# A change to a kernel

A Trainium2 kernel in raw Bass. Each change is traced through the code before it is run; then its result is given, and at the end why.

## The inputs

From the reference program:

~~~python
D_MODEL = 1024
BATCH = 1
SEQ = 256
DEPTH = 2
N_MIXERS = 2
N_META = 16
D_FF = 2816
CONV_WIDTH = 3
HEAD_DIM = 64
V_DIM = 2 * HEAD_DIM
N_HEADS = D_MODEL // (2 * HEAD_DIM)
ROT_DIM = HEAD_DIM // 4
ROPE_THETA = 500000.0
Q_BLOCK = 128
FRONT_PAD = Q_BLOCK - N_META
N_CONV_LAYERS = (DEPTH + N_MIXERS - 1) // N_MIXERS
N_ATTN_LAYERS = DEPTH // N_MIXERS
NORM_EPS = 1e-6
SUBLN_EPS = 1e-5
NEG_INF = -1e30
DEPTH_2 = 1
HEAD_DIM_2 = 128
DSA_HEADS = 4
MOBA_HEADS = 4
IDX_HEADS = 8
IDX_DIM = 64
DSA_TOPK_MAX = 256
MOBA_BLOCK = 256
MOBA_TOPK = 3
D_FF_2 = -(-8 * D_MODEL // 768) * 256
ROPE_THETA_2 = 10000.0
EPS = 1e-6
NEG = -1e30
DSA_Q_BLOCK = 128
MOBA_Q_BLOCK = 32
DSA_W = DSA_HEADS * HEAD_DIM_2
MOBA_W = MOBA_HEADS * HEAD_DIM_2
IN_SIZES = (DSA_W, DSA_W, DSA_W, IDX_HEADS * IDX_DIM, IDX_DIM, IDX_HEADS,
            MOBA_W, MOBA_W, MOBA_W, D_MODEL, D_MODEL)
IN_W = sum(IN_SIZES)
N_MOD = 6
_drawn_inputs = setup_inputs
def setup_inputs(seed=0):
    out = dict(first_inputs(seed))
    for name, value in second_inputs(seed + 1).items():
        if name != "x":
            out[name + "_2"] = value
    return out
def setup_inputs(seed=0):
    import zlib
    import numpy as np
    out = dict(_drawn_inputs(seed))
    spreads = {}
    factors = {'attn_subln_g': 4.648,
     'ln_ffn2': 3.121,
     'b_mod_2': 3.16,
     'g_mix_norm_2': 8.0,
     'g_ffn_norm_2': 6.875,
     'g_q_dsa_2': 8.0,
     'g_k_dsa_2': 8.0,
     'g_q_moba_2': 8.0,
     'g_k_moba_2': 8.0}
    for name, (base, spread) in spreads.items():
        noise = np.random.default_rng([zlib.crc32(name.encode()), seed]).standard_normal(out[name].shape)
        drawn = base * np.exp(spread * noise) if base else spread * noise
        out[name] = __import__('jax').numpy.asarray(drawn.astype(out[name].dtype))
    for name, factor in factors.items():
        out[name] = (out[name] * factor).astype(out[name].dtype)
    return out
~~~

## The kernel

This version passes the check below. Parts that the changes do not touch are left out, as marked.

~~~python
import math
from contextlib import ExitStack
import numpy as np
import concourse.bass as bass
from concourse import mybir
F32, F32R, BF16 = mybir.dt.float32, mybir.dt.float32r, mybir.dt.bfloat16
ACT = mybir.ActivationFunctionType
ALU = mybir.AluOpType
AX = mybir.AxisListType
P = 128
D = 1024
KT = D // P
SEQ, META = 256, 16
TOK = SEQ + META
FF = 2816
FT = FF // P
UNIT = 2048
RING = 4
GROUP = 4
# ... lines 20 to 26 left out
MOD_UNITS = 24
MOD_PARTS = 4
MOD_PER = MOD_UNITS // MOD_PARTS
# ... lines 30 to 41 left out
class Stage:
    def __init__(self, plan, name, units, tiles, tokens, k_outer, quad_banks=False, tail=False):
        self.name, self.units, self.tiles, self.T = name, units, tiles, tokens
        self.u0, self.t0 = plan["u"], plan["t"]
        self.tail = tail
# ... lines 47 to 49 left out
        self.quad = quad_banks
# ... lines 51 to 57 left out
        for n in range(units):
            if k_outer:
                last = n == units - 1
            elif name == "w_in":
                last = n % 2 == 0
            else:
                last = n % 2 == 1
# ... lines 65 to 72 left out
    def bank(self, t):
        return (t - self.t0) % 4 if self.quad else t % 8
def build(nc, w_units, mod_units, x_in, vectors, constants, tables2, out):
    ctx = ExitStack()
    with ctx:
# ... lines 78 to 82 left out
        stages = {}
        def stage(name, key, units, tiles, tokens, k_outer, quad=False):
            stages[key] = Stage(plan, name, units, tiles, tokens, k_outer, quad,
                                tail=k_outer and key not in ("br_dsa", "br_moba"))
# ... lines 87 to 151 left out
        w_hi = sb("w_hi", [P, RING, UNIT], F32R)
        w_lo = sb("w_lo", [P, RING, UNIT], F32R)
        h = sb("h", [P, KT, TOK])
        x_hi = sb("x_hi", [P, KT, TOK], F32R)
        x_lo = sb("x_lo", [P, KT, TOK], F32R)
        f = sb("f", [P, KT, TOK])
        pair_a = sb("pair_a", [P, 2, TOK])
# ... lines 159 to 163 left out
        sq = norm_part("sq", 0, [P, 2, TOK])
        sq_sum = norm_part("sq_sum", 8 * TOK, [P, TOK])
        std_col = norm_part("std_col", 12 * TOK, [P, 4])
# ... lines 167 to 178 left out
        eps = sb("eps", [P, 3])
# ... lines 180 to 183 left out
        mask = sb("mask", [P, TOK], BF16)
        ident_b = sb("ident_b", [P, P], BF16)
# ... lines 186 to 188 left out
        ones, ident = con[:, C_ONES:C_ONES + P], con[:, C_IDENT:C_IDENT + P]
        rot1, rot2, rot_i = (con[:, c:c + P] for c in (C_ROT1, C_ROT2, C_ROTI))
        cos1, sin1 = con[:, C_COS1:C_COS1 + TOK], con[:, C_SIN1:C_SIN1 + TOK]
        ps = ctx.enter_context(nc.psum_tensor("ps", [P, 8, 512], F32))
# ... lines 193 to 196 left out
        S = {n: sem(n) for n in (
            "hi_ready", "lo_ready", "weights_used", "tile_done", "tile_evicted",
            "x_hi_ready", "x_ready", "act_in_ready", "a_hi_ready", "a_ready", "silu_done",
            "sq_ready", "sq_used", "sumsq_ready", "stats_done", "std_ready", "rstd_columns", "rstd_spread", "rstd_kept", "f_ready",
            "h_ready", "full_ready", "head_columns", "head_spread",
            "silu_c_ready", "mod_used", "mod_psum", "mod_evicted", "lam_in", "lam_sums", "lam_exp",
# ... lines 203 to 207 left out
        class Count:
            def __init__(self):
                self.n = {}
            def up(self, name, k=1):
                self.n[name] = self.n.get(name, 0) + k
                return self.n[name]
            def now(self, name):
                return self.n.get(name, 0)
# ... lines 216 to 221 left out
        def _(sp):
# ... lines 223 to 226 left out
            with sp.Fori(1, n_units // RING) as i:
                for s in range(RING):
                    sp.wait_ge(S["lo_ready"], RING * i + (s - RING + 1))
                    sp.dma_start(raw[:, s, :], w_units[RING * i + s]).then_inc(raw_loaded[s], 16)
            sp.wait_ge(out_stored, 16 * KT)
        @block.gpsimd
        def _(gp):
# ... lines 234 to 244 left out
        @block.tensor
        def _(pe):
            c = Count()
            def three_pass(dst, slot, col, hi, lo, start, stop):
                wh, wl = w_hi[:, slot, col:col + P], w_lo[:, slot, col:col + P]
# ... lines 250 to 255 stand in the diff
                    if st.after_tail:
                        return
                    if st.first_fresh:
                        n = st.evicted(st.t0)
                pe.wait_ge(S["tile_evicted"], n + shift)
            def group(st, g, xs, i=0, x_base=None, bank_busy=None, between=None):
                for half in range(2):
                    u = st.u0 + 2 * g + half + (1 if st.name == "w_in" else 0)
# ... lines 264 to 272 stand in the diff
                                if bank_busy is not None:
                                    bank_busy(m)
                            ins = three_pass(ps[:, st.bank(t), 0:st.T], u % RING, (kk * GROUP + m) * P,
                                             xs[0][:, k, 0:st.T], xs[1][:, k, 0:st.T], k == 0, k == KT - 1)
                            if k == KT - 1:
                                ins.then_inc(S["tile_done"], 1)
                        if between is not None:
                            for job in between.get(k, ()):
# ... lines 281 to 290 left out
            def k_outer(st, xs, a_base, done=(), done_units=0, busy=None):
                for n in range(st.units):
                    u = st.u0 + n
                    pe.wait_ge(S["lo_ready"], u + 1)
                    last = n == st.units - 1
# ... lines 296 to 300 left out
                    for kk, m in order:
# ... lines 302 to 304 left out
                        if k == 0:
                            wait_bank(st, st.t0 + m)
# ... lines 307 to 310 left out
                        if k == 2 * st.units - 1:
                            ins.then_inc(S["tile_done"], 1)
                    if not last:
                        ins.then_inc(S["weights_used"], 1)
            def starts(T):
                return [0, P] if T == 2 * P else [0, P, T - P]
            def column_sums(T, bank):
                pe.wait_ge(S["sumsq_ready"], c.up("sumsq_ready"))
                for n, at_token in enumerate(starts(T)):
# ... lines 320 to 346 stand in the diff
                if m in (None, 3):
                    pe.wait_ge(S["rstd_kept"], c.now("rstd_kept"))
            def lambda_sums():
                pe.wait_ge(S["lam_in"], 1)
                pe.matmul(ps[:, 7, 0:2], ones, lam[:, 0:2], start=True, stop=True).then_inc(S["lam_sums"], 1)
# ... lines 352 to 358 stand in the diff
                group(st, 0, (x_hi, x_lo), x_base=x_base, between=between)
            def first_groups(st, x_base, part=None):
                bank = side_bank(st)
                group_0(st, x_base, part)
                spread(st.T, bank)
                c.up("rstd_kept")
                group(st, 1, (x_hi, x_lo), bank_busy=lambda m: wait_side(part, m))
            def gate_up(n, x_base, part=None, deferred=True):
                st = stages["up", n]
                if deferred:
                    first_groups(st, x_base, part)
                else:
                    group(st, 0, (x_hi, x_lo), x_base=x_base)
                    group(st, 1, (x_hi, x_lo), bank_busy=lambda m: wait_side(part, m))
                with pe.Fori(0, 4) as i:
                    group(st, 2, (x_hi, x_lo), i)
                    group(st, 3, (x_hi, x_lo), i)
                group(st, 10, (x_hi, x_lo))
# ... lines 377 to 396 stand in the diff
                    if n:
                        pe.wait_ge(S[name], n)
            def turn(g, w):
                at_token = (0, META, META + P)[w]
                bank7_free()
                pe.wait_ge(S["tile_evicted"], qkv.evicted(qkv.t0 + GROUP * (V_GROUP[g] + 1)))
                for m in range(4):
                    ins = pe.transpose(ps[:, 7, m * P:(m + 1) * P], v1_T[:, m, at_token:at_token + P], ident)
                ins.then_inc(S["turned"], 1)
                c.up("turned")
            def rot(g, m, bank=7):
                if bank == 7:
                    bank7_free()
                else:
                    pe.wait_ge(S["probs_ready"], 2 * c.now("scored"))
                pe.wait_ge(S["tile_evicted"], qkv.evicted(qkv.t0 + GROUP * (QK_GROUP[g] + 1)))
# ... lines 413 to 471 left out
            xs = (x_hi, x_lo)
# ... lines 473 to 514 left out
            attn_out = stages["attn_out"]
# ... lines 516 to 519 left out
            pe.wait_ge(S["tile_evicted"], attn_out.evicted(attn_out.t0))
# ... lines 521 to 533 left out
            early_slab(2)
            early_slab(3)
            subln_spread(0)
            subln_spread(1, bank=6)
            pe.wait_ge(S["o_evicted"], 16)
# ... lines 539 to 551 stand in the diff
                for k in range(KT):
                    pe.wait_ge(S["x_ready"], X0["w_in"] + k + 1)
                    for m in range(2):
                        if k == 0:
                            wait_bank(w_in, w_in.t0 + m)
                        ins = three_pass(ps[:, m, 0:SEQ], u % RING, (k * 2 + m) * P, x_hi[:, k, 0:SEQ],
                                         x_lo[:, k, 0:SEQ], k == 0, k == KT - 1)
                        if k == KT - 1:
                            ins.then_inc(S["tile_done"], 2)
# ... lines 561 to 566 left out
            def key_and_weights():
                pe.wait_ge(S["mod_evicted"], 4)
                bank7_free()
                pe.wait_ge(S["tile_evicted"], w_in.evicted(w_in.t0 + GROUP))
# ... lines 571 to 582 left out
            def idx_scores(r):
# ... lines 584 to 588 left out
                for b, i in enumerate(heads):
                    rows = slice(64 * (i % 2), 64 * (i % 2) + 64)
                    col = b // 2 * n
# ... lines 592 to 611 left out
            def scores2(s):
# ... lines 613 to 615 left out
                bias = sel[:, qt, 0:n] if which == 0 else mask[:, TOK - P:TOK]
# ... lines 617 to 628 left out
            def turn_p2(s):
# ... lines 630 to 632 left out
                for comp in range(2):
                    for kt in range(n):
                        col = (comp * n + kt) * P
# ... lines 636 to 674 left out
            group(w_in, 8, xs, between={
                0: [lambda: scores2(4)],
                2: [lambda: scores2(5), lambda: turn_p2(4)], 3: [lambda: values2(4)],
                4: [lambda: scores2(6), lambda: turn_p2(5)], 5: [lambda: values2(5)],
                6: [lambda: scores2(7), lambda: turn_p2(6)], 7: [lambda: values2(6)]})
            group(w_in, 9, xs, between={1: [lambda: turn_p2(7)], 2: [lambda: values2(7)]})
            group(w_in, 10, xs)
            bank7_free()
# ... lines 683 to 689 stand in the diff
        def _(dve):
            c = Count()
            nxt = [0]
            def chain(ins):
                ins.then_inc(S["vec_chain"], 1)
                dve.wait_ge(S["vec_chain"], c.up("vec_chain"))
            def low_part(u, i=0):
# ... lines 697 to 721 stand in the diff
                st = stages["up", n]
                T, t, e = st.T, st.t0 + GROUP * g, E0["up", n] + g
                b = t % 8
                gate, up = pair_a[:, :, 0:T], pair_b[:, :, 0:T]
                if A0["up", n] + g > 0:
                    dve.wait_ge(S["a_ready"], A0["up", n] + 2 * g + 4 * i)
                dve.wait_ge(S["tile_done"], t + 2 + 8 * i)
                if n < 4:
                    dve.tensor_tensor(gate, ps[:, b:b + 2, 0:T], bcast(rstd, T), ALU.mult).then_inc(S["tile_evicted"], 2)
                else:
                    dve.tensor_copy(gate, ps[:, b:b + 2, 0:T]).then_inc(S["tile_evicted"], 2)
                dve.wait_ge(S["tile_done"], t + 4 + 8 * i)
                if n < 4:
                    dve.tensor_tensor(up, ps[:, b + 2:b + 4, 0:T], bcast(rstd, T), ALU.mult).then_inc(S["tile_evicted"], 2)
# ... lines 736 to 739 left out
                dve.tensor_tensor(up, gate, up, ALU.mult).then_inc(S["act_in_ready"], 1)
# ... lines 741 to 759 left out
            def mod_part(part):
                for n in range(MOD_PER):
# ... lines 762 to 764 left out
                    elif n == 0:
                        dve.wait_ge(S["mod_psum"], part)
# ... lines 767 to 774 left out
            def mod_evict(part, bank):
                cols = slice(2 * MOD_PER * part, 2 * MOD_PER * (part + 1))
                dve.wait_ge(S["mod_psum"], part + 1)
                dve.tensor_tensor(mod[:, cols], ps[:, bank, 288:288 + 2 * MOD_PER],
                                  vec[:, V_BMOD + 2 * MOD_PER * part:V_BMOD + 2 * MOD_PER * (part + 1)],
                                  ALU.add).then_inc(S["mod_evicted"], 1)
            def down(n, mod_work=iter(())):
                st = stages["down", n]
                for n, u in enumerate(range(nxt[0], end_of(st) + 1)):
# ... lines 784 to 801 stand in the diff
                dve.reciprocal(r_col[:, 0:n], std_col[:, 0:n]).then_inc(S["rstd_columns"], 1)
                if between is not None:
                    between()
                dve.wait_ge(S["rstd_spread"], c.up("rstd_spread"))
# ... lines 806 to 818 stand in the diff
                mod_evict(part, 6)
                dve.wait_ge(S["mod_evicted"], MOD_PARTS)
                for w in range(2):
                    dve.tensor_scalar(gain2[:, 8 * w:8 * w + 8], mod[:, 8 + 24 * w:16 + 24 * w], 1.0, None, ALU.add)\
                       .then_inc(S["vec_chain"], 1)
                dve.wait_ge(S["vec_chain"], c.up("vec_chain", 2))
                for w in range(2):
                    chain(dve.tensor_tensor(gain2[:, 8 * w:8 * w + 8], gain2[:, 8 * w:8 * w + 8],
                                            vec[:, V_GMIX + 8 * w:V_GMIX + 8 * w + 8], ALU.mult))
            def update_and_prepare(T, off, gain, next_gain, shift, normed, nx, update=True, spread=None, part=None, src=None, between=None):
# ... lines 829 to 874 stand in the diff
                           .then_inc(S["vec_chain"], 1)
                        c.up("vec_chain")
                    k = m - 1
                    if 0 <= k < 8:
                        dve.wait_ge(S["vec_chain"], c.now("vec_chain") - (1 if m < 8 else 0))
                        dve.tensor_scalar(f[:, k, 0:T], f[:, k, 0:T], next_gain[:, k:k + 1], shift[:, k:k + 1],
                                          ALU.mult, ALU.add).then_inc(S["full_ready"], 1)
                    k = m - 2
                    if k >= 0:
                        dve.wait_ge(S["x_hi_ready"], c.up("x_hi_ready"))
                        dve.tensor_tensor(x_lo[:, k, 0:T], f[:, k, 0:T], x_hi[:, k, 0:T].bitcast(F32),
                                          ALU.subtract).then_inc(S["x_ready"], 1)
            def before_evictions(nx, deferred=True, part=None):
                split_to(nx.u0 + 4)
                if deferred:
                    root(nx.T, between=lambda: split_to(nx.u0 + 5))
                    dve.tensor_copy(rstd[:, 0:nx.T], ps[:, side_bank(nx), 0:nx.T]).then_inc(S["rstd_kept"], 1)
# ... lines 892 to 895 left out
            def ln(layer, which):
                at_col = V_LN + 8 * (6 * layer + which)
                return vec[:, at_col:at_col + 8]
            def side_bank(st):
                return 7 if st.quad else st.bank(st.t0 + 7)
# ... lines 901 to 908 left out
            update_and_prepare(TOK, 0, None, ln(0, 0), None, False, stages["up", 0], update=False,
                               between={5: lambda: split_to(1)})
# ... lines 911 to 923 left out
            conv = stages["conv_in"]
# ... lines 925 to 932 left out
                        dve.wait_ge(S["tile_done"], t + 2 + 2 * q)
# ... lines 934 to 954 left out
                        dve.wait_ge(S["tile_done"], t + 2 + 2 * q)
# ... lines 956 to 971 left out
            up2 = stages["up", 2]
# ... lines 973 to 976 left out
            qkv = stages["qkv"]
# ... lines 978 to 982 left out
                    dve.wait_ge(S["tile_done"], t + m + 2)
# ... lines 984 to 989 left out
            def maxima(n, scale):
                s = c.now("scored")
                c.up("scored")
                col = small[:, s % 4, :]
# ... lines 994 to 996 left out
            def factors():
                s = c.now("weights_ready")
                c.up("weights_ready")
                col = small[:, s % 4, :]
# ... lines 1001 to 1005 left out
            def combine(s):
                n = META + P * (s % 2 + 1)
                col = factors()
# ... lines 1009 to 1018 left out
                dve.tensor_tensor(x, x, cos1, ALU.mult).then_inc(S["vec_chain"], 1)
# ... lines 1020 to 1127 left out
            def rotation(dst, which, x, r=None):
# ... lines 1129 to 1132 left out
                else:
                    x, dst = x[:, 2 * r:2 * r + 2, :], dst[:, 2 * r:2 * r + 2, :]
# ... lines 1135 to 1142 left out
                dve.tensor_tensor(x, x, cos, ALU.mult).then_inc(S["vec_chain"], 1)
# ... lines 1144 to 1147 left out
            def idx_add(r):
# ... lines 1149 to 1151 left out
                src = (work1, work2)[r % 2][:, :, :].rearrange("p a n -> p (a n)")
# ... lines 1153 to 1180 left out
            def normalise(s):
                n = P * (s % 2 + 1)
                col = factors()
# ... lines 1184 to 1208 left out
            u0 = w_in.u0
            split_to(u0 + 4)
            dve.wait_ge(S["tile_done"], w_in.t0 + 4)
# ... lines 1212 to 1291 left out
            dsa, moba, w_out = stages["br_dsa"], stages["br_moba"], stages["w_out"]
# ... lines 1293 to 1296 left out
                dve.wait_ge(S["tile_done"], t + 2)
# ... lines 1298 to 1304 left out
                    dve.wait_ge(S["tile_done"], t + 2)
# ... lines 1306 to 1321 left out
            last = stages["down", 4]
            for m in range(8):
                dve.wait_ge(S["tile_done"], last.t0 + m + 1)
# ... lines 1325 to 1327 left out
        def _(act):
            c = Count()
            nxt = [0]
# ... lines 1331 to 1334 left out
                    act.wait_ge(S[name], n + (8 if name == "tile_done" else 2) * i)
                act.activation(w_hi[:, u % RING, :], raw[:, u % RING, :], ACT.Copy).then_inc(S["hi_ready"], 1)
            def split_to(u_end):
                while nxt[0] < min(u_end, n_units):
                    high_part(nxt[0])
                    nxt[0] += 1
            def gated(n, g, i=0):
# ... lines 1342 to 1344 left out
                act.activation(pair_a[:, :, 0:T], pair_a[:, :, 0:T], ACT.Silu).then_inc(S["silu_done"], 1)
# ... lines 1346 to 1348 left out
            def gate_up(n):
# ... lines 1350 to 1360 left out
                    high_part(u + 2, i)
                    high_part(u + 3, i)
                nxt[0] = st.u0 + 25
                gated(n, 10)
            def square(m, src, T):
# ... lines 1366 to 1391 stand in the diff
                        act.wait_ge(S["h_ready"], c.up("h_ready"))
                    if not full:
                        act.activation(x_hi[:, m, 0:T], h[:, m, off:off + T], ACT.Identity,
                                       scale=next_gain[:, m:m + 1]).then_inc(S["x_hi_ready"], 1)
# ... lines 1396 to 1404 stand in the diff
            def before_evictions(nx, bank):
                split_to(nx.u0 + 5)
                root(nx.T, bank)
            def ln(layer, which):
                at_col = V_LN + 8 * (6 * layer + which)
                return vec[:, at_col:at_col + 8]
            def side_bank(st):
                return 7 if st.quad else st.bank(st.t0 + 7)
            act.wait_ge(vectors_loaded, 16)
            act.wait_ge(h_loaded, 16)
            prepare(TOK, 0, ln(0, 0), False, None, update=False, split_after=3)
            split_to(3)
            act.wait_ge(S["lam_sums"], 1)
            act.activation(lam[:, 2:4], ps[:, 7, 0:2], ACT.Exp).then_inc(S["lam_exp"], 1)
            before_evictions(stages["up", 0], side_bank(stages["up", 0]))
# ... lines 1420 to 1426 stand in the diff
                if g >= 4:
                    for q, src in enumerate((pair_a, pair_b)):
                        k = 4 * (g - 4) + 2 * q
# ... lines 1430 to 1442 stand in the diff
                c.up("scored")
                col = small[:, s % 4, :]
                act.wait_ge(S["max_ready"], s + 1)
                if s:
                    act.wait_ge(S["weights_ready"], s)
                for comp in range(2):
                    act.activation(pair_a[:, comp, 0:n], ps[:, 4 + comp, 0:n], ACT.Exp, bias=col[:, 2 + comp:3 + comp],
                                   scale=scale, accum_out=col[:, 4 + comp:5 + comp]).then_inc(S["probs_ready"], 1)
# ... lines 1451 to 1457 left out
            def store_o(s):
                head, cols = s // 2, slice(P * (s % 2), P * (s % 2) + P)
                act.wait_ge(S["pv_done"], s + 1)
                act.activation(o1[:, head, cols], ps[:, 6, 3 * P:4 * P], ACT.Copy).then_inc(S["o_evicted"], 1)
# ... lines 1462 to 1469 left out
            def subln_std(half):
# ... lines 1471 to 1473 left out
                act.activation(head_col[:, 0:8], ps[:, 7, 0:8], ACT.Sqrt,
                               bias=eps[:, 1:2], scale=1.0 / P).then_inc(S["head_std"], 1)
# ... lines 1476 to 1479 left out
            def split():
# ... lines 1481 to 1538 left out
            for s in range(12, 16):
                store_p(s)
                if s < 15:
                    exps(s + 1)
                store_o(s)
# ... lines 1544 to 1553 stand in the diff
            def qk_std(n):
                act.wait_ge(S["head_sums"], 2 + n + 1)
                act.wait_ge(S["head_columns"], 2 + n)
                act.activation(head_col[:, 0:8], ps[:, 7, 0:8], ACT.Sqrt,
                               bias=eps[:, 0:1], scale=1.0 / P).then_inc(S["head_std"], 1)
            def relu(r):
# ... lines 1560 to 1562 left out
                dst = (work1, work2)[r % 2][:, :, :].rearrange("p (b a) n -> p b (a n)", b=2)
                act.activation(dst, ps[:, 4:6, :], ACT.Relu).then_inc(S["idx_relu"], 1)
            def store_v2(n):
                act.wait_ge(S["turned"], 6 + n + 1)
                act.activation((v_a, v_b)[n // 2][:, n % 2, :, :], ps[:, 7, :].rearrange("p (a n) -> p a n", a=4),
                               ACT.Copy).then_inc(S["v_stored"], 1)
# ... lines 1569 to 1575 left out
            def store_o2(s):
                head = 4 * (s // 4) + 2 * (s // 2 % 2)
                cols = slice(P * (s % 2), P * (s % 2) + P)
# ... lines 1579 to 1644 left out
            for k in range(4):
                act.wait_ge(S["tile_evicted"], w_in.evicted(w_in.t0 + GROUP * (k + 9)))
                act.activation(gates[:, 4 * k:4 * k + 4, :], gates[:, 4 * k:4 * k + 4, :], ACT.Sigmoid)\
                   .then_inc(S["gate_ready"], 1)
            dsa, moba = stages["br_dsa"], stages["br_moba"]
            split_to(end_of(dsa) + 3)
            split_to(end_of(moba) + 3)
            for m in range(0, 8, 2):
# ... lines 1653 to 1659 stand in the diff
            n_h = c.now("h_ready")
            for m in range(KT):
                act.wait_ge(S["h_ready"], n_h + m + 1)
                act.dma_start(out[:, m, :], h[:, m, META:TOK]).then_inc(out_stored, 16)
def _constants():
# ... lines 1665 to 1678 left out
    def table(tokens, dim, theta, block):
        half = dim // 2
# ... lines 1681 to 1692 left out
def _layout(a):
# ... lines 1694 to 1726 left out
    def columns(v):
        return v.reshape(-1, P).T
    cols = []
# ... lines 1730 to 1752 left out
~~~

## The check

Each version is built for the chip and then run in the instruction-level simulator with its race detector on. The run must end, and the outputs must be finite and agree with the reference within bounds. A version can fail by a data race, a semaphore race, a deadlock, NaN or inf, wrong values, a read of memory that it has not written, or a refusal by the build. The simulator fills memory that was never written with NaN and refuses most reads of bytes that still belong to an earlier tile.

## Change 1, to the kernel above

~~~diff
--- before.py
+++ after.py
@@ -250,6 +250,9 @@
                 pe.matmul(dst, wh, hi, start=start, stop=False)
                 pe.matmul(dst, wh, lo, start=False, stop=False)
                 return pe.matmul(dst, wl, hi, start=False, stop=stop)
+            def hi_passes(dst, slot, col, hi):
+                pe.matmul(dst, w_hi[:, slot, col:col + P], hi, start=True, stop=False)
+                pe.matmul(dst, w_lo[:, slot, col:col + P], hi, start=False, stop=False)
             def wait_bank(st, t, shift=0):
                 n = st.evicted(t - (3 if st.quad else 7))
                 if t < st.t0 + (4 if st.quad else 8):
@@ -264,9 +267,23 @@
                     pe.wait_ge(S["lo_ready"], u + 1 + 4 * i)
                     for kk in range(4):
                         k = 4 * half + kk
+                        hi_first = x_base is not None and k == 0 and st.u0 > 0
+                        if hi_first:
+                            pe.wait_ge(S["x_hi_ready"], x_base + 1)
+                            for m in range(GROUP):
+                                t = st.t0 + GROUP * g + m + (4 if st.name == "w_in" else 0)
+                                wait_bank(st, t, 8 * i)
+                                if bank_busy is not None:
+                                    bank_busy(m)
+                                hi_passes(ps[:, st.bank(t), 0:st.T], u % RING, m * P, xs[0][:, 0, 0:st.T])
                         if x_base is not None:
                             pe.wait_ge(S["x_ready"], x_base + k + 1)
-                        for m in range(GROUP):
+                        if hi_first:
+                            for m in range(GROUP):
+                                t = st.t0 + GROUP * g + m + (4 if st.name == "w_in" else 0)
+                                pe.matmul(ps[:, st.bank(t), 0:st.T], w_hi[:, u % RING, m * P:m * P + P],
+                                          xs[1][:, 0, 0:st.T], start=False, stop=False)
+                        for m in range(0 if not hi_first else GROUP, GROUP):
                             t = st.t0 + GROUP * g + m + (4 if st.name == "w_in" else 0)
                             if k == 0:
                                 wait_bank(st, t, 8 * i)
@@ -320,27 +337,47 @@
                     ins = pe.matmul(ps[:, bank, n:n + 1], sq_sum[:, at_token:at_token + P], ones[:, 0:1],
                                     start=True, stop=True)
                 ins.then_inc(S["stats_done"], 1)
+                c.up("sq_ready", KT)
+            def column_sums_split(T, bank):
+                pe.wait_ge(S["sumsq_ready"], c.up("sumsq_ready"))
+                for n, at_token in enumerate(starts(T)):
+                    pe.matmul(ps[:, bank + n, 0:1], sq_sum[:, at_token:at_token + P], ones[:, 0:1], start=True, stop=False)
+                pe.wait_ge(S["sq_ready"], c.up("sq_ready", KT))
+                for n, at_token in enumerate(starts(T)):
+                    ins = pe.matmul(ps[:, bank + n, 0:1], sq[:, 1, at_token:at_token + P], ones[:, 0:1],
+                                    start=False, stop=True)
+                ins.then_inc(S["stats_done"], 1)
+            def keep_busy(nx, n):
+                for _ in range(n):
+                    pe.matmul(ps[:, nx.bank(nx.t0), 0:TOK], ident_b[:, :], mask[:, :], start=True, stop=True)
             def spread(T, bank):
                 pe.wait_ge(S["rstd_columns"], c.up("rstd_columns"))
                 for n, at_token in enumerate(starts(T)):
                     ins = pe.matmul(ps[:, bank, at_token:at_token + P], r_col[:, n:n + 1].broadcast_to([P, P]), ident,
                                     start=True, stop=True)
                 ins.then_inc(S["rstd_spread"], 1)
-            def stats(T, bank, evict=True):
+            def stats(nx, evict=True, filler=13):
                 if evict:
-                    pe.wait_ge(S["f_ready"], c.up("f_ready", 8))
-                column_sums(T, bank)
-                spread(T, bank)
+                    pe.wait_ge(S["f_ready"], c.up("f_ready", 7))
+                column_sums_split(nx.T, sum_bank(nx))
+                keep_busy(nx, 5)
+                if evict:
+                    pe.wait_ge(S["f_ready"], c.up("f_ready"))
+                spread(nx.T, side_bank(nx))
+                keep_busy(nx, filler)
+            def sum_bank(st):
+                return 4 if st.quad else st.bank(st.t0 + 4)
             def side_bank(st):
                 return 7 if st.quad else st.bank(st.t0 + 7)
             def mod_bank(st):
                 return 6 if st.quad else st.bank(st.t0 + 6)
-            def mod_sums(part, bank):
+            def mod_sums(part, bank, columns):
                 pe.wait_ge(S["mod_used"], MOD_PER * (part + 1))
-                for n in range(2 * MOD_PER):
+                for n in columns:
                     ins = pe.matmul(ps[:, bank, 288 + n:289 + n], mod_acc[:, n // 2, (n % 2) * P:(n % 2) * P + P],
                                     ones[:, 0:1], start=True, stop=True)
-                ins.then_inc(S["mod_psum"], 1)
+                if columns[-1] == 2 * MOD_PER - 1:
+                    ins.then_inc(S["mod_psum"], 1)
             def wait_side(part, m=None):
                 if part is not None and m in (None, 2):
                     pe.wait_ge(S["mod_evicted"], part + 1)
@@ -352,7 +389,9 @@
             def group_0(st, x_base, part=None):
                 between = {KT - 2: [lambda: column_sums(st.T, side_bank(st))]}
                 if part is not None:
-                    between[3] = [lambda: mod_sums(part, mod_bank(st))]
+                    for k in range(6):
+                        job = (lambda columns: lambda: mod_sums(part, mod_bank(st), columns))(range(2 * k, 2 * k + 2))
+                        between[k] = [job] + between.get(k, [])
                 if st.u0 == 0:
                     between[5] = [lambda: lambda_sums()]
                     between[6] = [lambda: pe.wait_ge(S["lam_exp"], 1)] + between[6]
@@ -377,20 +416,20 @@
             gate_up(0, 0)
             k_outer(stages["down", 0], (a_hi, a_lo), A0["up", 0])
             conv = stages["conv_in"]
-            stats(TOK, side_bank(conv))
+            stats(conv)
             first_groups(conv, X0["conv_in"], 0)
             with pe.Fori(0, 2) as i:
                 group(conv, 2, (x_hi, x_lo), i)
                 group(conv, 3, (x_hi, x_lo), i)
             k_outer(stages["conv_out"], (a_hi, a_lo), A0["conv_in"])
-            stats(TOK, side_bank(stages["up", 1]))
+            stats(stages["up", 1])
             gate_up(1, X0["up", 1])
             k_outer(stages["down", 1], (a_hi, a_lo), A0["up", 1])
-            stats(TOK, side_bank(stages["up", 2]))
+            stats(stages["up", 2])
             gate_up(2, X0["up", 2], 1)
             k_outer(stages["down", 2], (a_hi, a_lo), A0["up", 2])
             qkv = stages["qkv"]
-            stats(TOK, 7)
+            stats(qkv)
             def bank7_free():
                 for name, n in (("v_stored", c.now("turned")), ("rotation_read", c.now("rotated")),
                                 ("head_std", c.now("head_sums")), ("act_in_ready", I0["qkv"] + c.now("head_spread"))):
@@ -539,13 +578,15 @@
             last_reads = {m: (lambda n: lambda: pe.wait_ge(S["act_in_ready"], I0["qkv"] + n))(n)
                           for m in range(8) for bank, n in ((7, 3), (6, 4)) if attn_out.bank(attn_out.t0 + m) == bank}
             k_outer(attn_out, a_in, A0["qkv"], done=early, done_units=2, busy=last_reads)
-            stats(SEQ, side_bank(stages["up", 3]))
+            stats(stages["up", 3])
             gate_up(3, X0["up", 3])
             k_outer(stages["down", 3], (a_hi, a_lo), A0["up", 3])
             w_in = stages["w_in"]
-            stats(SEQ, 7)
-            mod_sums(3, 6)
-            stats(SEQ, 7, evict=False)
+            stats(w_in, filler=0)
+            for n in range(0, 2 * MOD_PER, 2):
+                mod_sums(3, 6, range(n, n + 2))
+                keep_busy(w_in, 6)
+            stats(w_in, evict=False)
             def small_group():
                 u = w_in.u0
                 pe.wait_ge(S["lo_ready"], u + 1)
@@ -683,7 +724,7 @@
             k_outer(stages["br_dsa"], (o2_hi, o2_lo), A0["w_in"])
             k_outer(stages["br_moba"], (o2_hi[:, 4:8, :], o2_lo[:, 4:8, :]), A0["w_in"] + 4)
             k_outer(stages["w_out"], (z_hi, z_lo), A0["br"])
-            stats(SEQ, side_bank(stages["up", 4]), evict=False)
+            stats(stages["up", 4], evict=False)
             gate_up(4, X0["up", 4], deferred=False)
             k_outer(stages["down", 4], (a_hi, a_lo), A0["up", 4])
         @block.vector
@@ -697,25 +738,27 @@
                 dve.wait_ge(S["hi_ready"], u + 1 + 4 * i)
                 dve.tensor_tensor(w_lo[:, u % RING, :], raw[:, u % RING, :], w_hi[:, u % RING, :].bitcast(F32),
                                   ALU.subtract).then_inc(S["lo_ready"], 1)
-            halves = [0]
+            quarters = [0]
             def split_to(u_end):
                 while nxt[0] < min(u_end, n_units):
-                    if halves[0]:
-                        low_half()
+                    if quarters[0]:
+                        low_piece(4 - quarters[0])
                     else:
                         low_part(nxt[0])
                         nxt[0] += 1
-            def low_half():
-                u, half = nxt[0], halves[0]
-                halves[0] = 1 - half
-                cols = slice(half * UNIT // 2, (half + 1) * UNIT // 2)
-                if half == 0:
+            def low_piece(n):
+                u, first = nxt[0], quarters[0]
+                quarters[0] = (first + n) % 4
+                cols = slice(first * UNIT // 4, (first + n) * UNIT // 4)
+                if first == 0:
                     dve.wait_ge(S["hi_ready"], u + 1)
                 ins = dve.tensor_tensor(w_lo[:, u % RING, cols], raw[:, u % RING, cols],
                                         w_hi[:, u % RING, cols].bitcast(F32), ALU.subtract)
-                if half == 1:
+                if first + n == 4:
                     ins.then_inc(S["lo_ready"], 1)
                     nxt[0] += 1
+            def low_half():
+                low_piece(2 if quarters[0] % 2 == 0 else 1)
             def bcast(row, T, n=2):
                 return row[:, 0:T].unsqueeze(1).broadcast_to([P, n, T])
             def gated_eviction(n, g, i=0):
@@ -784,18 +827,18 @@
                     if n in (0, 1, 3, 4, 6, 7):
                         next(mod_work, None)
                     split_to(u + 1)
-            def add_square(m, T):
-                if m == 0:
+            def add_square(m, T, last=7):
+                if m == 0 or m > last:
                     return
                 dve.wait_ge(S["sq_ready"], c.now("sq_ready") + m + 1)
                 first = sq[:, 0, 0:T] if m == 1 else sq_sum[:, 0:T]
                 if m > 1:
                     dve.wait_ge(S["sq_used"], c.now("sq_used") + m - 1)
                 dve.tensor_tensor(sq_sum[:, 0:T], first, sq[:, m % 2, 0:T], ALU.add)\
-                   .then_inc(S["sq_used" if m < 7 else "sumsq_ready"], 1)
-            def squares_done():
+                   .then_inc(S["sq_used" if m < last else "sumsq_ready"], 1)
+            def squares_done(last=7):
                 c.up("sq_ready", 8)
-                c.up("sq_used", 6)
+                c.up("sq_used", last - 1)
             def root(T, between=None):
                 n = 2 if T == 2 * P else 3
                 dve.wait_ge(S["std_ready"], c.up("std_ready"))
@@ -806,13 +849,17 @@
             def tail(st, gain, nx, next_gain, shift=None, normed=True, part=None):
                 T = st.T
                 off = TOK - T
-                split_to(nx.u0 + 1)
+                split_to(nx.u0 + 2)
                 if normed:
                     for m in range(8):
-                        add_square(m, T)
-                    squares_done()
-                    low_half()
-                    root(T, between=lambda: low_half())
+                        dve.wait_ge(S["tile_done"], st.t0 + m + 1)
+                        dve.tensor_copy(f[:, m, 0:T], ps[:, st.bank(st.t0 + m), 0:T]).then_inc(S["f_ready"], 1)
+                        add_square(m, T, last=6)
+                    squares_done(last=6)
+                    c.up("f_ready", 8)
+                    low_piece(1)
+                    dve.wait_ge(S["f_ready"], c.now("f_ready"))
+                    root(T, between=lambda: low_piece(1))
                 update_and_prepare(T, off, gain, next_gain, shift, normed, nx, spread=ps[:, side_bank(nx), :], part=part,
                                    src=None if normed else st)
             def second_gains(part):
@@ -829,46 +876,45 @@
                 n_h = c.now("h_ready")
                 n_v = c.now("vec_chain")
                 deferred = shift is None
+                last = 7 if deferred else 6
                 for m in range(8 + 2):
+                    if update and m < 8 and normed:
+                        if m >= 2:
+                            dve.wait_ge(S["h_ready"], n_h + m - 1)
+                        dve.tensor_tensor(pair_a[:, m % 2, 0:T], f[:, m, 0:T], spread[:, 0:T], ALU.mult)\
+                           .then_inc(S["vec_chain"], 1)
+                        c.up("vec_chain")
+                    if m >= 2 and nx is not None:
+                        add_square(m - 2, T, last)
                     if update and m < 8:
                         if normed:
-                            if m >= 2:
-                                dve.wait_ge(S["h_ready"], n_h + m - 1)
-                            dve.tensor_tensor(pair_a[:, m % 2, 0:T], f[:, m, 0:T], spread[:, 0:T], ALU.mult)\
-                               .then_inc(S["vec_chain"], 1)
-                            c.up("vec_chain")
+                            scaled = pair_a[:, m % 2, 0:T]
+                            dve.wait_ge(S["vec_chain"], n_v + m + 1)
+                        else:
+                            scaled = ps[:, src.bank(src.t0 + m), 0:T]
+                            dve.wait_ge(S["tile_done"], src.t0 + m + 1)
+                        dve.scalar_tensor_tensor(h[:, m, off:off + T], scaled, gain[:, m:m + 1], h[:, m, off:off + T],
+                                                 ALU.mult, ALU.add).then_inc(S["h_ready"], 1)
                     k = m - 1
-                    if update and 0 <= k < 8:
-                        if normed:
-                            scaled = pair_a[:, k % 2, 0:T]
-                            dve.wait_ge(S["vec_chain"], n_v + k + 1)
-                        else:
-                            scaled = ps[:, src.bank(src.t0 + k), 0:T]
-                            dve.wait_ge(S["tile_done"], src.t0 + k + 1)
-                        dve.scalar_tensor_tensor(h[:, k, off:off + T], scaled, gain[:, k:k + 1], h[:, k, off:off + T],
-                                                 ALU.mult, ALU.add).then_inc(S["h_ready"], 1)
-                    k = m - 2
-                    if k >= 0 and nx is not None:
-                        if deferred:
-                            dve.wait_ge(S["x_hi_ready"], c.up("x_hi_ready"))
-                            dve.scalar_tensor_tensor(x_lo[:, k, 0:T], h[:, k, off:off + T], next_gain[:, k:k + 1],
-                                                     x_hi[:, k, 0:T].bitcast(F32), ALU.mult, ALU.subtract)\
-                               .then_inc(S["x_ready"], 1)
-                        add_square(k, T)
+                    if 0 <= k < 8 and deferred:
+                        dve.wait_ge(S["x_hi_ready"], c.up("x_hi_ready"))
+                        dve.scalar_tensor_tensor(x_lo[:, k, 0:T], h[:, k, off:off + T], next_gain[:, k:k + 1],
+                                                 x_hi[:, k, 0:T].bitcast(F32), ALU.mult, ALU.subtract)\
+                           .then_inc(S["x_ready"], 1)
                     if between is not None and m in between:
                         between[m]()
                 if update:
                     c.up("h_ready", 8)
                 if nx is None:
                     return
-                squares_done()
+                squares_done(last)
                 if deferred:
                     return
                 if part is not None:
                     second_gains(part)
                 else:
-                    low_half()
-                root(T, between=low_half)
+                    low_piece(1)
+                root(T, between=lambda: low_piece(1))
                 for m in range(8 + 2):
                     if m < 8:
                         dve.tensor_tensor(f[:, m, 0:T], h[:, m, off:off + T], spread[:, 0:T], ALU.mult)\
@@ -1366,26 +1412,26 @@
                 if m >= 2:
                     act.wait_ge(S["sq_used"], c.now("sq_used") + max(1, m - 2))
                 act.activation(sq[:, m % 2, 0:T], src, ACT.Square).then_inc(S["sq_ready"], 1)
-            def root(T, bank):
+            def root(T, bank, split=False):
                 act.wait_ge(S["stats_done"], c.up("stats_done"))
                 n = 2 if T == 2 * P else 3
-                act.activation(std_col[:, 0:n], ps[:, bank, 0:n], ACT.Sqrt, bias=eps[:, 0:1], scale=1.0 / D)\
+                sums = ps[:, bank:bank + n, 0] if split else ps[:, bank, 0:n]
+                act.activation(std_col[:, 0:n], sums, ACT.Sqrt, bias=eps[:, 0:1], scale=1.0 / D)\
                    .then_inc(S["std_ready"], 1)
-            def tail(st, nx, next_gain, full=False, normed=True, bank=None):
+            def sum_bank(st):
+                return 4 if st.quad else st.bank(st.t0 + 4)
+            def tail(st, nx, next_gain, full=False, normed=True):
                 T = st.T
                 off = TOK - T
-                split_to(nx.u0 + 2)
+                split_to(nx.u0 + 3)
                 act.activation(eps[:, 2:3], eps[:, 0:1], ACT.Sqrt)
                 if normed:
                     for m in range(8):
-                        sums = ps[:, st.bank(st.t0 + m), 0:T]
                         act.wait_ge(S["tile_done"], st.t0 + m + 1)
-                        square(m, sums, T)
-                        act.activation(f[:, m, 0:T], sums, ACT.Copy).then_inc(S["f_ready"], 1)
-                    c.up("sq_used", 6)
-                    root(T, bank)
-                    split_to(nx.u0 + 3)
-                prepare(T, off, next_gain, full, bank)
+                        square(m, ps[:, st.bank(st.t0 + m), 0:T], T)
+                    c.up("sq_used", 5)
+                    root(T, sum_bank(nx), split=True)
+                prepare(T, off, next_gain, full, sum_bank(nx))
             def prepare(T, off, next_gain, full, bank, update=True, split_after=None):
                 for m in range(8):
                     if update:
@@ -1396,9 +1442,9 @@
                     square(m, h[:, m, off:off + T], T)
                     if m == split_after:
                         split_to(1)
-                c.up("sq_used", 6)
+                c.up("sq_used", 5 if full else 6)
                 if full:
-                    root(T, bank)
+                    root(T, bank, split=True)
                     for m in range(8):
                         act.wait_ge(S["full_ready"], c.up("full_ready"))
                         act.activation(x_hi[:, m, 0:T], f[:, m, 0:T], ACT.Copy).then_inc(S["x_hi_ready"], 1)
@@ -1420,7 +1466,7 @@
             act.activation(silu_c[:, :], vec[:, V_C:V_C + 8], ACT.Silu).then_inc(S["silu_c_ready"], 1)
             gate_up(0)
             conv = stages["conv_in"]
-            tail(stages["down", 0], conv, ln(0, 2), bank=side_bank(conv))
+            tail(stages["down", 0], conv, ln(0, 2))
             before_evictions(conv, side_bank(conv))
             for g in range(6):
                 split_to(conv.u0 + 2 * g + 5)
@@ -1430,13 +1476,13 @@
                         act.wait_ge(S["act_in_ready"], I0["conv_in"] + 2 * (g - 4) + q + 1)
                         act.activation(a_hi[:, k:k + 2, :], src[:, :, :], ACT.Copy).then_inc(S["a_hi_ready"], 1)
             up1, up2, qkv, up3, w_in = (stages["up", 1], stages["up", 2], stages["qkv"], stages["up", 3], stages["w_in"])
-            tail(stages["conv_out"], up1, ln(0, 4), bank=side_bank(up1))
+            tail(stages["conv_out"], up1, ln(0, 4))
             before_evictions(up1, side_bank(up1))
             gate_up(1)
-            tail(stages["down", 1], up2, ln(1, 0), bank=side_bank(up2))
+            tail(stages["down", 1], up2, ln(1, 0))
             before_evictions(up2, side_bank(up2))
             gate_up(2)
-            tail(stages["down", 2], qkv, ln(1, 2), bank=7)
+            tail(stages["down", 2], qkv, ln(1, 2))
             before_evictions(qkv, 7)
             def soften(n, scale):
                 s = c.now("scored")
@@ -1544,10 +1590,10 @@
             subln_std(1)
             subln_hi(2)
             subln_hi(3)
-            tail(stages["attn_out"], up3, ln(1, 4), bank=side_bank(up3))
+            tail(stages["attn_out"], up3, ln(1, 4))
             before_evictions(up3, side_bank(up3))
             gate_up(3)
-            tail(stages["down", 3], w_in, None, full=True, bank=7)
+            tail(stages["down", 3], w_in, None, full=True)
             def qk_squares(group, name):
                 act.wait_ge(S["tile_evicted"], w_in.evicted(w_in.t0 + GROUP * (group + 2)))
                 act.activation(f[:, 4:8, 0:SEQ], qkv2[name][:, :, :], ACT.Square).then_inc(S["head_sq"], 1)
@@ -1653,7 +1699,7 @@
                 act.wait_ge(S["act_in_ready"], I0["br"] + m // 2 + 1)
                 act.activation(z_hi[:, m:m + 2, :], gates[:, m:m + 2, :], ACT.Copy).then_inc(S["a_hi_ready"], 1)
             up4 = stages["up", 4]
-            tail(stages["w_out"], up4, None, full=True, normed=False, bank=side_bank(up4))
+            tail(stages["w_out"], up4, None, full=True, normed=False)
             split_to(up4.u0 + 5)
             gate_up(4)
             split_to(n_units)
~~~

### Trace

1. Hunks in order.
- PE: `hi_passes`, and `hi_first` in `group`; they touch `x_hi_ready`, `x_ready` and the stage's first four banks.
- PE: `column_sums_split` puts sums in column 0 of two or three banks and reads `sq[:, 1]`. `keep_busy` writes bank `nx.bank(nx.t0)` from `ident_b` and `mask`.
- PE: `stats` takes `nx`; `f_ready` is split 7+1; `sum_bank` is new. `mod_sums` takes columns and runs in six pieces.
- DVE: halves of a weight unit become quarters. `add_square` gets `last`. `tail` copies PSUM to `f` on DVE. The loop of `update_and_prepare` is reordered.
- ACT: `root` reads strided sums, `tail` only squares and splits one unit further, and call sites follow.

2. `hi_first`, k=0: four tiles get `w_hi*hi` (start=True) and `w_lo*hi`, then `w_hi*lo` with start=False after `x_ready`. These are the three products of `three_pass`, in four separate banks. The old loop becomes `range(4, 4)`, empty only for k=0. `ins` is assigned again at k=1..3 before the half ends. Sums are complete.

3. Can the earlier start hit a bank still being read? `wait_bank` can return at once after a tail. PE has already passed `f_ready` 8 and `sq_ready` 8 in `stats`, so both readers of all eight tiles are finished. DVE still reads `spread` in `t0+7`, while group 0 uses `t0..t0+3`. `x_hi_ready` and `x_ready` each rise by 8 per preparation, so `x_base + 1` means the new x_hi 0.

4. Counts for squares. With last=6, adds 1..5 raise `sq_used` (5) and add 6 raises `sumsq_ready`. Add 6 waits for now+5, which is met. ACT square 7 also waits for now+5: add 5 has read slot 1, which square 7 overwrites. DVE advances by `last - 1`, ACT by 5 when normed or full and 6 otherwise. PE advances `sq_ready` by 8 in both forms of column sums. All agree.

5. Is `sq[:, 1]` overwritten while PE reads it? The next squares on ACT follow `root`, which waits for `stats_done` on PE's last read. Next writes of `sq_sum` on DVE follow `std_ready`. Ordered.

6. Banks of the split sums. Stage up 0 starts at tile 0 with 44 tiles, so down 0 starts at 44 and conv_in at 52. Down 0 uses banks 4,5,6,7,0,1,2,3. Sums for conv_in go to `bank(56)`=0, then 1 and 2, the tiles m=4,5,6. The wait for seven `f_ready` covers DVE, and `sumsq_ready` implies `sq_ready` 7 for ACT. Tile m=7 is in bank 3 and untouched. Filler goes to bank 4, tile m=0.
For up 1→up 2: down 1 starts at 128, sums go to 4,5,6, filler to 0, spread to 7, and spread waits for the eighth `f_ready`.
Going into qkv, down 2 starts at 180: sums 4..6 hold m=0..2, filler bank 0 holds m=4, and spread bank 7 holds m=3. All are free.

7. Accumulation bits: each sum has its own bank, so a start=True clear cannot touch another open group. The Trainium skill's PSUM page gives the clear as a whole 2 KiB bank per written quadrant. The three banks explain the strided ACT operand, `[P, n]` on both sides.

8. w_in: does the second `stats` collide with `mod_evict` in bank 6? `sumsq_ready` is raised before `second_gains` reads bank 6, so PE may be running. T=256 gives `starts` of length 2, hence banks 4 and 5. Filler writes bank 0 and the spread waits for DVE. No overlap.
Column pieces 0..1 through 10..11 cover all twelve, and only the last raises `mod_psum`.

9. up 4, evict=False: DVE reads w_out tiles directly. Sums go to the banks of w_out m=4,5. PE passes `sumsq_ready` after squares 0..6, each behind its `h_ready`. Filler follows `sq_ready` 8, behind the eighth `h_ready`. Ordered.

10. Quarters. ACT splits to `u0+3` before its tail; DVE to `u0+2`. `low_piece(1)` then waits for `hi_ready` of u0+2, already queued on ACT. Its slot was unit u0-2, which is not the last of its stage and releases by `weights_used`. No cycle. Two pieces leave quarters=2, three for w_in; `split_to` finishes with `4 - quarters`. `lo_ready` rises once per unit.

11. DVE loop. Trip 0: product 0, chain wait n_v+1, h 0. Trip 3: product 3 after h 1, add 1, h 3, then x_lo 2 after x_hi 2. ACT at square 2 needs add 1, in trip 3 before x_hi 3 is needed: no cycle. Trip 8: add 6, x_lo 7. Trip 9: add 7 if last=7, nothing otherwise. At startup, `split_to(1)` runs after trip 5's x_hi 4 wait, later than ACT's split after m=3.

12. `f`: DVE writes it and waits for its own `f_ready` total before `root`, so later reads see complete data. PE counts 7+1 per normed tail, DVE 8.

13. PSUM reads in `tail`: DVE copy m and ACT square m both wait only for `tile_done` m+1 and may read one bank together. The bytes are only read, so memory order is intact, but the Trainium skill's PSUM page says such pairs raise a collision on hardware. Whether the detector counts two reads is not printed; this remains open.

14. `keep_busy` reads `mask` and `ident_b` from conv_in onward. Their loads and PE's order behind them are in left-out lines. Its results are overwritten by start=True.

15. Weighing: counts, banks and slots close. The riskiest proven access is the split sum over old tile banks, closed by `f_ready` 7 with `sumsq_ready`. The paired reads of step 13 and the load order of step 14 are the remaining race risks. A pass is the forecast.

Verdict before the run: it passes the check (chance of passing: 66 in 100).

### Result

The version failed with a data race.

~~~text
PsumBankConflict: PSUM bank conflict (core 0): Activation READ(ps) and the earlier DVE READ(ps) both use PSUM bank 4, partitions 0-31, and nothing orders them: the earlier instruction is DVE instruction #158 and engine Activation is only synchronized with DVE instructions through #155.
Prior Instruction I-10465 : DVE TensorCopy wait:S[tile_done]>=45 out=[dt.float32@f_set:[[2176, 128], [1, 272]]] in=[dt.float32@ps_set+2048:[[4096, 128], [1, 272]]]  update:S[f_ready]++1
Current Instruction I-13286 : ACT Activation wait:S[tile_done]>=45 out=[dt.float32@sq_74_set:[[544, 128], [1, 272]]] in=[dt.float32@ps_set+2048:[[4096, 128], [1, 272]], 0, 1, 0] func=ActivationFunctionType.Square  update:S[sq_ready]++1
~~~

## Trying a fix

Step 13 left this open. Both instructions wait for `tile_done` 45, tile m=0 of down 0, in bank 4; Activation is ordered only through DVE #155, not the copy, #158. Each copy must follow its square; gating the DVE copy on `sq_ready` orders all eight pairs.

~~~diff
--- before.py
+++ after.py
@@ -854,4 +854,5 @@
                     for m in range(8):
                         dve.wait_ge(S["tile_done"], st.t0 + m + 1)
+                        dve.wait_ge(S["sq_ready"], c.now("sq_ready") + m + 1)
                         dve.tensor_copy(f[:, m, 0:T], ps[:, st.bank(st.t0 + m), 0:T]).then_inc(S["f_ready"], 1)
                         add_square(m, T, last=6)
~~~

Copy m now follows square m, so the two reads of a bank no longer overlap. Square m needs at most add m-2, or add 1 for m=2, and these precede copy m on DVE: no cycle. Counts stay unchanged, since `squares_done` still advances `sq_ready` by 8 after the loop. The first message stopped the run early, so another fault, such as the left-out load order of `mask`, may still show. Chance of passing: 73 in 100.

The patched version passed the check.

The pass confirms that the added `sq_ready` wait cures the conflict; the patched version was not run on a chip. "Each copy must follow its square" is too strong: the reverse order would also separate the reads. The `tile_done` wait kept beside it is redundant, since the square already waited for it. The copy stays on DVE; given up is the overlap of copy m with square m.

## Why change 1 failed

Two different engines on one bank and quadrant must be ordered, reads included. The rule comes from the message and the Trainium skill's PSUM page, which measured ScalarE reads against VectorE reads raising `PSUM_COLLISION`, with mostly wrong data for the colliding readers, so such reads that overlap on a chip can return wrong values. Before the change ACT did both reads, square then `ACT.Copy`, and its queue kept them apart. This version was not run on a chip.

The trace in hindsight. Step 13 found the exact pair, then left the matter open with "Whether the detector counts two reads is not printed". The assumption was that intact bytes might satisfy the check. Yet the page it cites counts reads against reads and tells authors to guard by bank and quadrant. Read with that rule, the missing order that step 13 had found was reason enough to forecast a failure. Its "both wait only for `tile_done` m+1" is inexact: squares from m=2 on also wait for `sq_used`, but only for adds that precede copy m on DVE, so the pair stays unordered. The pair recurs in every normed `tail`.

Step 15 then ranked this unordered pair as a "remaining" risk beneath a closed access, and forecast a pass.

Step 6's banks recount correctly, but it checks PE against the readers, not the readers against each other. Step 14's doubt about `mask` and `ident_b` did not decide the case: the patched version passed with `keep_busy` untouched.

To carry over. When a change puts accesses of two engines, reads or writes, on one PSUM bank and quadrant, look for a semaphore wait that orders them in either direction, directly or through another engine. A shared wait on the producing matmul does not order two readers, and the PSUM page counts two reads by different engines at the same time as a collision.
